# A change to a kernel

A Trainium2 kernel in Tile for eight cores. Each change is traced through the code before it is run; then its result is given, and at the end why.

## The inputs

From the reference program:

~~~python
D_MODEL = 2048
BATCH = 1
SEQ = 256
DEPTH = 2
HEAD_DIM = 64
A_Q_HEADS = D_MODEL // (2 * HEAD_DIM)
A_KV_HEADS = 2
A_WINDOW = 128
B_HEADS = D_MODEL // (2 * HEAD_DIM)
C_HEADS = D_MODEL // HEAD_DIM
C_PAIRS = ((128, 1), (512, 4), (2048, 16))
BLOCK = 128
D_FF = ((8 * D_MODEL // 3 + 255) // 256) * 256
N_EVEN = (DEPTH + 1) // 2
N_ODD = DEPTH // 2
EVEN_IN = (A_Q_HEADS + 2 * A_KV_HEADS + 3 * B_HEADS) * HEAD_DIM
EVEN_OUT = (A_Q_HEADS + B_HEADS) * HEAD_DIM
ODD_IN = 3 * C_HEADS * HEAD_DIM
ODD_OUT = C_HEADS * HEAD_DIM
RMS_EPS = 1e-6
kernel_name = 'hybrid_swa_sink_stickbreak_dilated'
_drawn_inputs = setup_float32
def setup_float32(seed: int = 0) -> dict:
    key = jax.random.key(0)
    ks = jax.random.split(key, 15)
    def normal(k, shape, scale):
        return jax.random.normal(k, shape, jnp.float32) * scale
    out_scale = (2.0 * DEPTH) ** -0.5
    return {
        'x': normal(ks[0], (BATCH, SEQ, D_MODEL), 1.0),
        'attn_norm': 1.0 + normal(ks[1], (DEPTH, D_MODEL), 0.1),
        'ffn_norm': 1.0 + normal(ks[2], (DEPTH, D_MODEL), 0.1),
        'even_w_in': normal(ks[3], (N_EVEN, D_MODEL, EVEN_IN), D_MODEL ** -0.5),
        'even_q_norm': 1.0 + normal(ks[4], (N_EVEN, HEAD_DIM), 0.1),
        'even_k_norm': 1.0 + normal(ks[5], (N_EVEN, HEAD_DIM), 0.1),
        'even_sinks': normal(ks[6], (N_EVEN, A_Q_HEADS), 0.5),
        'even_w_out': normal(ks[7], (N_EVEN, EVEN_OUT, D_MODEL), EVEN_OUT ** -0.5 * out_scale),
        'odd_w_in': normal(ks[8], (N_ODD, D_MODEL, ODD_IN), D_MODEL ** -0.5),
        'odd_q_norm': 1.0 + normal(ks[9], (N_ODD, HEAD_DIM), 0.1),
        'odd_k_norm': 1.0 + normal(ks[10], (N_ODD, HEAD_DIM), 0.1),
        'odd_w_out': normal(ks[11], (N_ODD, ODD_OUT, D_MODEL), ODD_OUT ** -0.5 * out_scale),
        'ffn_w_gate': normal(ks[12], (DEPTH, D_MODEL, D_FF), D_MODEL ** -0.5),
        'ffn_w_up': normal(ks[13], (DEPTH, D_MODEL, D_FF), D_MODEL ** -0.5),
        'ffn_w_down': normal(ks[14], (DEPTH, D_FF, D_MODEL), D_FF ** -0.5 * out_scale),
    }
def setup_float32(seed=0):
    import zlib
    import numpy as np
    out = dict(_drawn_inputs(seed))
    spreads = {}
    factors = {'even_q_norm': 6.21,
     'even_k_norm': 5.646,
     'even_sinks': 23.683,
     'odd_q_norm': 4.162,
     'odd_k_norm': 4.096}
    for name, (base, spread) in spreads.items():
        noise = np.random.default_rng([zlib.crc32(name.encode()), seed]).standard_normal(out[name].shape)
        drawn = base * np.exp(spread * noise) if base else spread * noise
        out[name] = __import__('jax').numpy.asarray(drawn.astype(out[name].dtype))
    for name, factor in factors.items():
        out[name] = (out[name] * factor).astype(out[name].dtype)
    return out
def setup_inputs():
    return {k: jnp.asarray(v).astype(jnp.bfloat16) for k, v in setup_float32(0).items()}
~~~

## The kernel

This version passes the check below. Parts that the changes do not touch are left out, as marked.

~~~python
import numpy as np
import ml_dtypes
from concourse import mybir
import concourse.bass as bass
A = mybir.AluOpType
F = mybir.ActivationFunctionType
AX = mybir.AxisListType
BF = mybir.dt.bfloat16
F32 = mybir.dt.float32
ALL = ("core_a", "core_b", "hbm")
LEADS = {'w10': 36.2, 'wA0': 36.6, 'B1': 17.5, 'x': -21.4, 'gu10': 17.9, 'A0': 6.7, 'qkvB': 2.5, 'gu01': -29.2, 'dn01': 38.0, 'w00': -26.0, 'load': 1.3, 'wA1': 3.3, 'A1': -4.4, 'B0': 55.7, 'w11': 22.3, 'gu00': -24.9, 'qk11': 15.1, 'qk10': 47.2, 'w01': 22.4, 'dn11': -27.2, 'dn00': 45.5, 'gu11': 13.0, 'dn10': 15.9}
GROUPS = [list(range(8))]
NEG = -1.0e30
FLIGHT = 2.2
SLOTS = 16
EPS = 1e-6
def input_shard_spec():
    return {
        "ffn_norm": (None, ALL),
        "even_sinks": (None, ALL),
        "even_w_out": (None, None, ALL),
        "odd_w_out": (None, None, ALL),
        "ffn_w_gate": (None, None, ALL),
        "ffn_w_up": (None, None, ALL),
        "ffn_w_down": (None, None, ALL),
    }
# ... lines 27 to 48 left out
def kernel(tc, ins, outs):
# ... lines 50 to 53 left out
    tfd = nc.inline_tensor(tf, name="tabf")
    tbd = nc.inline_tensor(tb, name="tabb")
    tsd = nc.inline_tensor(ts, name="tabs")
    import contextlib
    es = contextlib.ExitStack()
    with es:
        wp = es.enter_context(tc.sbuf_pool(name="wp", bufs=1))
        cp = es.enter_context(tc.sbuf_pool(name="cp", bufs=1))
        ap_ = es.enter_context(tc.sbuf_pool(name="ap", bufs=1))
        sp = es.enter_context(tc.sbuf_pool(name="sp", bufs=2))
        pm = es.enter_context(tc.psum_pool(name="pm", bufs=2))
        pq = es.enter_context(tc.psum_pool(name="pq", bufs=2))
        def mm(s):
            return pm.tile([128, 512], F32, name="mm", tag=f"mm{s}")
        def sm(s, dt=F32):
            return pq.tile([128, 512 if dt == F32 else 1024], dt, name="sm", tag=f"sm{s}")
        def scr(s, tag, shape, dt, bufs=1):
            return sp.tile(shape, dt, name=tag, tag=f"{tag}{s}", bufs=bufs)
        wq = []
        def wdma(o, i, us, ahead=FLIGHT):
            d = nc.sync.dma_start(out=o, in_=i)
            total = 0.0
            for e, t in reversed(wq):
                total += t
                if total >= ahead:
                    tc.add_manual_dep(
# ... lines 80 to 86 left out
        xr = [ap_.tile([128, 2048], BF, name=f"xr{s}", tag=f"big{s}") for s in range(2)]
        for k in range(2):
            nc.sync.dma_start(out=xr[0][:, k * 1024:(k + 1) * 1024], in_=x[0, 0:128, k * 1024:(k + 1) * 1024])
        tabb = cp.tile([128, 384], BF, name="tabb_s")
        nc.scalar.dma_start(out=tabb[:, 0:128], in_=tbd[:, 0:128])
        grow = cp.tile([32, 128], BF, name="grow")
        nc.vector.memset(grow[:], 0.0)
        gk = cp.tile([32, 128], BF, name="gk")
# ... lines 95 to 97 left out
            nc.gpsimd.dma_start(out=gk[n:n + 1, 0:64], in_=ins[nm][0:1, :])
        sink = cp.tile([128, 2], BF, name="sink")
        nc.gpsimd.dma_start(out=sink[:], in_=ins["even_sinks"][0, :].partition_broadcast(128))
        nc.scalar.preload_act_table_set("natural_log_exp_and_others")
        wi = ins["even_w_in"]
        wAB = wp.tile([128, 16, 768], BF, name="wAB", tag="wq")
        wA = wAB[:].rearrange("p c n -> p (c n)")[:, 0:4096].rearrange("p (c n) -> p c n", c=16)
        wB = wAB[:].rearrange("p c n -> p (c n)")[:, 4096:4096 + 6144].rearrange("p (c n) -> p c n", c=16)
        def rows(src):
            return src.rearrange("(c p) n -> p c n", p=128)
        def icol(w, off, n, k0=0, k1=16):
            return rows(w[0, k0 * 128:k1 * 128, bass.ds(off, n)])
        kvoff = nc.sync.snap((pid // 4) * 64)
        for k0 in (0, 8):
            k1 = k0 + 8
            wdma(wA[:, k0:k1, 0:128], icol(wi, pid * 128, 128, k0, k1), 1.45, 3.0)
            wdma(wA[:, k0:k1, 128:192], icol(wi, kvoff + 1024, 64, k0, k1), 0.73, 3.0)
            wdma(wA[:, k0:k1, 192:256], icol(wi, kvoff + 1152, 64, k0, k1), 0.73, 3.0)
            if k0 == 0:
                nc.sync.dma_start(out=xr[1][:], in_=x[0, 128:256, :])
        slp = cp.tile([128, 6], F32, name="slp")
        nc.sync.dma_start(out=slp[:], in_=tsd[bass.ds(pid, 1), :].squeeze(0).partition_broadcast(128))
        nc.sync.dma_start(out=tabb[:, 128:384], in_=tbd[:, 128:384])
        for k0, k1, j in [(k0, k0 + 4, j) for k0 in range(0, 16, 4) for j in range(2)] + [(0, 8, 2), (8, 16, 2)]:
            wdma(wB[:, k0:k1, j * 128:(j + 1) * 128], icol(wi, pid * 128 + (1280 + 1024 * j), 128, k0, k1), 0.182 * (k1 - k0), 3.0)
        xo = ap_.tile([128, 2, 256], BF, name="xo", tag="xb0")
        nc.sync.dma_start(out=xo[:], in_=x[0, :, bass.ds(pid * 256, 256)].rearrange("(b t) f -> t b f", t=128))
        for l in range(2):
            nc.sync.dma_start(out=grow[16 + 2 * l:18 + 2 * l, :], in_=ins["ffn_norm"][l, :].rearrange("(c p) -> c p", p=128))
        nc.sync.dma_start(out=grow[20:22, :], in_=ins["attn_norm"][1, bass.ds(pid * 256, 256)].rearrange("(c p) -> c p", p=128))
        mcd = cp.tile([128, 256], F32, name="mcd")
        nc.sync.dma_start(out=mcd[:], in_=tfd[:, :])
        gu_w = {}
        wd = [None, None]
        def load_wo(l):
            wo = wp.tile([128, 16, 256], BF, name=f"wo{l}", tag="wo")
            src = ins["even_w_out" if l == 0 else "odd_w_out"]
            for q in range(8):
                wdma(wo[:, 2 * q:2 * q + 2, :], rows(src[0, q * 256:(q + 1) * 256, :]), 0.4)
            return wo
        wo0 = load_wo(0)
        def load_gu(l, fc):
            f0, f1 = ((0, 384), (384, 704))[fc]
            for t, nm in (("g", "ffn_w_gate"), ("u", "ffn_w_up")):
                tag = t + ((("a", "a"), ("c", "a"))[l][t == "u"] if fc == 0 else "b")
                w = wp.tile([128, 16, f1 - f0], BF, name=f"{t}{l}{fc}", tag=tag)
                gu_w[l, fc, t] = w
                for k0 in range(0, 16, 2):
                    wdma(w[:, k0:k0 + 2, :], rows(ins[nm][l, k0 * 128:(k0 + 2) * 128, f0:f1]), (0.6, 0.5)[fc])
        def load_down(l):
            ts_ = [wp.tile([128, 5120 if i else 6144], BF, name=f"wd{l}{i}", tag=(f"wd{i}", ("ga", "uc")[i])[l]) for i in range(2)]
            wd[l] = [ts_[k // 3][:, (k % 3) * 2048:(k % 3 + 1) * 2048].rearrange("p (r f) -> p r f", r=8) for k in range(5)]
            wh = ts_[1][:, 4096:5120]
            wd[l].append(wh)
            w = ins["ffn_w_down"][l, :, :].rearrange("(r k) f -> k r f", k=704)
            for k in range(5):
                for q in range(0, 8, 2):
                    wdma(wd[l][k][:, q:q + 2, :], w[k * 128:(k + 1) * 128, q:q + 2, :], 0.4)
            for h in range(2):
                o = wh[64 * h:64 * h + 64, :]
                if l == 0:
                    wdma(o.rearrange("p (r f) -> p r f", r=8), w[640:704, :, h * 128:(h + 1) * 128], 0.75)
                else:
                    wdma(o.rearrange("p (r f) -> p r f", r=4), w[640:704, h::2, :], 0.4)
        load_gu(0, 0)
        load_gu(0, 1)
        load_down(0)
        ident = tabb[:, 0:128]
        negmask = tabb[:, 128:256].unsqueeze(1).to_broadcast([128, 2, 128])
        negtri = tabb[:, 256:384]
        dist = cp.tile([128, 256], BF, name="dist")
        nc.gpsimd.iota(dist[:], pattern=[[-1, 256]], base=128, channel_multiplier=1, allow_small_or_imprecise_dtypes=True)
        negones = cp.tile([128, 128], BF, name="negones")
        nc.vector.memset(negones[:], -1.0)
        onesf = cp.tile([128, 128], F32, name="onesf")
        nc.vector.memset(onesf[:], 1.0)
        ones1 = cp.tile([128, 1], BF, name="ones1")
        nc.vector.memset(ones1[:], 1.0)
        eyef = cp.tile([128, 128], F32, name="eyef")
        nc.gpsimd.tensor_copy(eyef[:], ident)
        gT = cp.tile([128, 16], F32, name="gT")
        gO = cp.tile([128, 6], F32, name="gO")
        gqk = cp.tile([128, 2], F32, name="gqk")
        qz = [cp.tile([128, 2, 2, 128], BF, name=f"qz{j}") for j in range(2)]
        for s in range(2):
            for j in range(2):
                nc.gpsimd.memset(qz[j][:, s], 0.0)
        biasA = cp.tile([128, 2, 256], F32, name="biasA")
        biasC = cp.tile([128, 4, 256], F32, name="biasC")
        nsink = cp.tile([128, 2], F32, name="nsink")
        x0T = ap_.tile([128, 2, 256], F32, name="x0T", tag="xres")
        def slope_bias(bias, n, off, msk):
            for h in range(n):
                nc.gpsimd.tensor_scalar(out=bias[:, h, :], in0=dist[:], scalar1=slp[:, off + h:off + h + 1], scalar2=None, op0=A.mult)
                if msk is not None:
                    nc.gpsimd.tensor_tensor(out=bias[:, h, :], in0=bias[:, h, :], in1=msk, op=A.add)
                    continue
                for step, base in ((-1, 128), (1, -1)):
                    nc.gpsimd.affine_select(out=bias[:, h, :], in_=bias[:, h, :], pattern=[[step, 256]], compare_op=A.is_ge, fill=NEG,
                                            base=base, channel_multiplier=-step)
        tasks = []
        stage = ["x"]
        class Task:
            def __init__(self, eng, dur, fn, deps, at):
                self.eng, self.dur, self.fn, self.at = eng, dur, fn, at
                self.bump = 50.0 if eng == "P" and dur < 0.1 else 0.0
                self.stage = "load" if eng == "Q" else stage[0]
                self.deps = [d for d in deps if d is not None]
                self.succ = []
                self.idx = len(tasks)
                self.start = None
                for d in self.deps:
                    d.succ.append(self)
                tasks.append(self)
        def T(eng, dur, fn, *deps, at=0.0):
            return Task(eng, dur, fn, deps, at)
        def load(us, *deps):
            q = T("Q", us, None, *deps, *stream[-1:])
            stream.append(q)
            return T("X", 0.35, None, q)
        def arrive(us, fn, first, *deps):
            e = T("X", 0, fn, first, *deps) if fn is not None else None
            q = T("Q", us, None, T("X", 0.9, None, first))
            q.bump = 1000.0
            return T("X", 0.7, None, q, e)
        stream = []
        def hand_off(a, b):
            return 0.0 if a.eng in "XQ" or b.eng in "XQ" or (a.eng == b.eng == "P") else 0.13 if a.eng == b.eng else 0.2
        def plan():
            for t in reversed(tasks):
                t.path = t.dur + max([hand_off(t, u) + u.path for u in t.succ], default=0.0)
            free = {"P": 0.0, "D": 0.0, "A": 0.0, "Q": 0.0}
            for t in tasks:
                t.lead = LEADS.get(t.stage, 0.0) + t.bump
            todo = list(tasks)
            order = []
            while todo:
                best = None
                cands = {}
                for t in todo:
                    if any(d.start is None for d in t.deps):
                        continue
                    ready = max([t.at] + [d.start + d.dur + hand_off(d, t) for d in t.deps])
                    st = max(ready, free.get(t.eng, 0.0))
                    cands.setdefault(t.eng, []).append((st, t))
                for eng, cs in cands.items():
                    if eng == "X":
                        st, t = min(cs, key=lambda c: (c[0], c[1].idx))
                    else:
                        s0 = min(c[0] for c in cs)
                        st, t = max((c for c in cs if c[0] <= s0 + 0.02), key=lambda c: (c[1].path + c[1].lead, -c[1].idx))
                    if best is None or st < best[0]:
                        best = (st, t)
                st, t = best
                t.start = st
                if t.eng in free:
                    free[t.eng] = st + t.dur
                todo.remove(t)
                order.append(t)
            return order
        def run():
            order = plan()
            pe = 10.5
            for t in order:
                if t.eng == "P":
                    if t.start - pe > 0.5 and t.start < 50.0:
                        fill(max(1, int((t.start - pe - 0.2) / 0.27)))
                    pe = t.start + t.dur
                if t.fn is not None:
                    t.fn()
        wt = ap_.tile([128, 512], BF, name="warm", tag="xb1")
        nc.vector.memset(wt[:], 0.0)
        def fill(n):
            pw = mm(1)
            for i in range(n):
                nc.tensor.matmul(pw[:, :], lhsT=wt[:, 0:128], rhs=wt[:], start=True, stop=True)
        def small(s, n, nm):
            return scr(s, nm, [128, n], F32, 2)
        def rsqrt(s, out, v, n, nm):
            lv = small(s, 8, "l" + nm)
            nc.scalar.activation(out=lv[:, 0:n], in_=v, func=F.Ln)
            nc.scalar.activation(out=out, in_=lv[:, 0:n], func=F.Exp, scale=-0.5)
        streams = []
        def hold(cc, after):
            if after is not None:
                tc.add_manual_dep(
                    cc.barrier_signals[0], after.ins.name,
                    mybir.DependencyInfo(mybir.DependencyClass.Sync, mybir.DependencyReason.DATA),
                    reason="the ready signal is not urgent")
        def gather(st, src, dst, after=None):
            streams.append(st)
            with tc.collective(replica_groups=GROUPS, shared_outs=[dst], sems=SLOTS if st == "a0" else 1, stream=(st, len(streams))) as cc:
                hold(cc, after)
                inc = cc.remote_dma_broadcast_einops(dst, src, remote_sem=cc.sems[-1], repeat="R p f -> S p R f")
                cc.wait_inc(cc.sems[-1], inc, acquire=[dst])
        def alltoall(st, src, dst):
            with tc.collective(replica_groups=GROUPS, shared_outs=[dst], sems=1, stream=st) as cc:
                inc = cc.remote_dma_broadcast_einops(dst, src, remote_sem=cc.sems[0], rearrange="R p S f -> S p R f")
                cc.wait_inc(cc.sems[0], inc, acquire=[dst])
        N = 0.000513
        class NS:
            pass
        Rb = cp.tile([128, 256], F32, name="Rb")
        xT2 = ap_.tile([128, 16, 256], BF, name="xT2", tag="P")
        rr, vv, evv = [None, None], [None, None], [None, None]
        t_small = T("X", 0, None, at=12.3)
        def f_gT1():
            f_gT1.pt = sm(0, BF)
            nc.tensor.transpose(f_gT1.pt[:, 0:16], grow[0:16, :], ident[0:16, 0:16])
        t = T("P", 0.05, f_gT1, t_small)
        t_gT = T("D", 0.08, lambda: nc.vector.tensor_copy(gT[:], f_gT1.pt[:, 0:16]), t)
        def f_gk1():
            nc.vector.tensor_copy(gk[:, 64:128], gk[:, 0:64])
        def f_gk2():
            f_gk2.pt = sm(0, BF)
            nc.tensor.transpose(f_gk2.pt[:, 0:32], gk[:, :], ident[0:32, 0:32])
        def f_gk3():
            gkt = cp.tile([128, 4], F32, name="gkt")
            nc.vector.tensor_copy(gkt[:], f_gk2.pt[:, 0:4])
            for l in range(2):
                nc.vector.scalar_tensor_tensor(out=gqk[:, l:l + 1], in0=gkt[:, 2 * l:2 * l + 1], scalar=0.125,
                                               in1=gkt[:, 2 * l + 1:2 * l + 2], op0=A.mult, op1=A.mult)
        t = T("D", 0.08, f_gk1, T("X", 0, None, at=17.0))
        t = T("P", 0.05, f_gk2, t)
        t_gqk = T("D", 0.35, f_gk3, t)
        def f_cA():
            nc.gpsimd.tensor_scalar(out=nsink[:], in0=sink[:], scalar1=-1.0, scalar2=None, op0=A.mult)
            slope_bias(biasA, 2, 0, None)
        t_cA = T("X", 3.2, f_cA, at=20.7)
        t_cC = T("X", 10, lambda: slope_bias(biasC, 4, 2, mcd[:]), at=50.0)
        def xprep(s, arr):
            q = NS()
            def squares(k):
                if k == 0:
                    q.ssx = small(s, 2, "ssx")
                junk = scr(s, "sc", [128, 1024], BF)
                nc.scalar.activation(out=junk[:], in_=xr[s][:, k * 1024:(k + 1) * 1024], func=F.Square, accum_out=q.ssx[:, k:k + 1])
            def tr(g):
                q.pt = q.__dict__.setdefault("pts", {})
                q.pts[g] = sm(s, BF)
                for k in range(4):
                    c = 4 * g + k
                    nc.tensor.transpose(q.pts[g][:, k * 128:(k + 1) * 128], xr[s][:, c * 128:(c + 1) * 128], ident)
            def ev(g):
                nc.vector.tensor_tensor(
                    out=xT2[:, 4 * g:4 * g + 4, s * 128:(s + 1) * 128], in0=q.pts[g][:, 0:512].rearrange("p (c t) -> p c t", c=4),
                    in1=gT[:, 4 * g:4 * g + 4].unsqueeze(2).to_broadcast([128, 4, 128]), op=A.mult)
            def vn():
                s1 = small(s, 1, "s1")
                nc.vector.tensor_tensor(out=s1[:], in0=q.ssx[:, 0:1], in1=q.ssx[:, 1:2], op=A.add)
                norm_v(s, s1)
            evs, sqs = [], []
            for g in range(4):
                t = T("P", 0.27, lambda g=g: tr(g), arr[g // 2], t_small, evs[g - 2] if g >= 2 else None)
                evs.append(T("D", 0.61, lambda g=g: ev(g), t, t_gT))
            for k in range(2):
                sqs.append(T("A", 1.05, lambda k=k: squares(k), arr[k], *sqs))
            t = T("D", 0.4, vn, sqs[1])
            t_r = T("A", 0.33, lambda: norm_r(s), t)
            return evs, t_r
        def norm_v(s, ssum):
            v = small(s, 1, "v")
            nc.vector.tensor_scalar(out=v[:], in0=ssum[:], scalar1=1.0 / 2048, scalar2=EPS, op0=A.mult, op1=A.add)
            e = small(s, 1, "ev")
            nc.vector.tensor_scalar(out=e[:], in0=v[:], scalar1=EPS, scalar2=None, op0=A.mult)
            vv[s], evv[s] = v, e
        def norm_r(s):
            r = small(s, 1, "r")
            rsqrt(s, r[:], vv[s][:], 1, "r")
            rr[s] = r
        t_ev, t_r = [None, None], [None, None]
        t_in = T("X", 0, None, at=11.88)
        wAt = [load(2.92, t_in)]
        x1a = load(1.55)
        wAt.append(load(2.92))
        load(0.25)
        wBt = [load(1.46) for k in range(4)]
        wVt = [load(1.46) for k in range(2)]
        t_xo = load(0.36)
        load(0.4)
        wo0t = load(3.2)
        tw0 = {(fc, n): [load((1.2, 1.0)[fc]) for k in range(4)] for fc in range(2) for n in "gu"}
        t_wd0 = [[load(1.6) for k in range(n)][-1] for n in (3, 3)]
        xa = [T("X", 0, None, at=12.3), T("X", 0, None, at=13.1)]
        t_ev[0], t_r[0] = xprep(0, xa)
        t_ev[1], t_r[1] = xprep(1, [x1a, x1a])
        dg = ap_.tile([128, 256], F32, name="dgr", tag="xa1")
        sr = NS()
        def f_dg(s):
            nc.vector.tensor_scalar(out=dg[:, s * 128:(s + 1) * 128], in0=eyef[:], scalar1=rr[s][:], scalar2=None, op0=A.mult)
        def f_rb():
            sr.p = sm(1)
            nc.tensor.matmul(sr.p[:, 0:256], lhsT=onesf[:], rhs=dg[:], start=True, stop=True)
        td = [T("D", 0.2, lambda s=s: f_dg(s), t_r[s]) for s in range(2)]
        t = T("P", 0.6, f_rb, *td)
        t_Rb = T("A", 0.27, lambda: nc.scalar.copy(Rb[:], sr.p[:, 0:256]), t)
        def softattn(s, smm, vs, bias, neg_sink, dst, ready, t_bias, t_v, prev=None):
            nb = s + 1
            nk = nb * 128
            q = NS()
            def f_S():
                q.S = sm(s)
                q.Sv = q.S[:, 0:2 * nk].rearrange("p (h k) -> p h k", h=2)
                for h in range(2):
                    pairs = smm(h)
                    for i, (lh, rh) in enumerate(pairs):
                        nc.tensor.matmul(q.Sv[:, h, :], lhsT=lh, rhs=rh, start=(i == 0), stop=(i == len(pairs) - 1))
            def f_ttr():
                q.sc = scr(s, "sc", [128, 2, 256], F32)
                q.nm = small(s, 2, "nm")
                for h in range(2):
                    nc.vector.tensor_tensor_reduce(
                        out=q.sc[:, h, 0:nk], in0=q.Sv[:, h, :], in1=bias[:, h, 256 - nk:256], scale=-1.0,
                        scalar=-NEG if neg_sink is None else neg_sink[:, h:h + 1], op0=A.add, op1=A.min, accum_out=q.nm[:, h:h + 1])
                if neg_sink is not None:
                    q.es = small(s, 2, "es")
                    nc.vector.tensor_tensor(out=q.es[:], in0=q.nm[:], in1=neg_sink[:], op=A.subtract)
            def f_exp():
                q.p = scr(s, "p", [128, 2, 256], BF)
                q.den = small(s, 2, "den")
                for h in range(2):
                    nc.scalar.activation(out=q.p[:, h, 0:nk], in_=q.sc[:, h, 0:nk], func=F.Exp, bias=q.nm[:, h:h + 1], scale=-1.0,
                                         accum_out=q.den[:, h:h + 1])
                if neg_sink is not None:
                    q.ee = small(s, 2, "ee")
                    nc.scalar.activation(out=q.ee[:], in_=q.es[:], func=F.Exp)
            def f_pn():
                if neg_sink is not None:
                    nc.vector.tensor_tensor(out=q.den[:], in0=q.den[:], in1=q.ee[:], op=A.add)
                rd = small(s, 2, "rd")
                nc.vector.reciprocal(rd[:], q.den[:])
                q.pn = scr(s, "pn", [128, 2, 256], BF)
                for h in range(2):
                    nc.vector.tensor_scalar(out=q.pn[:, h, 0:nk], in0=q.p[:, h, 0:nk], scalar1=rd[:, h:h + 1], scalar2=None, op0=A.mult)
            def f_tr():
                q.pt = sm(s, BF)
                for h in range(2):
                    for b in range(nb):
                        i = h * nb + b
                        nc.tensor.transpose(q.pt[:, i * 128:(i + 1) * 128], q.pn[:, h, b * 128:(b + 1) * 128], ident)
            def f_pT():
                q.pT = scr(s, "pT", [128, 512], BF)
                nc.vector.tensor_copy(q.pT[:, 0:2 * nk], q.pt[:, 0:2 * nk])
            def f_pv():
                q.po = sm(s)
                for h in range(2):
                    for b in range(nb):
                        i = h * nb + b
                        nc.tensor.matmul(q.po[64 * h:64 * h + 64, 0:128], lhsT=vs(b, h), rhs=q.pT[:, i * 128:(i + 1) * 128],
                                         start=(b == 0), stop=(b == nb - 1))
            p = prev or NS()
            g = lambda n: getattr(p, n, None)
            n1 = len(smm(0)) if neg_sink is None else 2
            t = T("P", 2 * n1 * nk * N, f_S, *ready, g("ttr"))
            q.ttr = T("D", (0.53, 0.8)[s] + (0.1 if neg_sink is not None else 0), f_ttr, t, t_bias, g("exp"))
            q.exp = T("A", (0.8, 1.0)[s] + (0.1 if neg_sink is not None else 0), f_exp, q.ttr, g("pn_"))
            q.pn_ = T("D", (0.55, 0.62)[s] + (0.2 if neg_sink is not None else 0), f_pn, q.exp, g("tr"))
            q.tr = T("P", (0.13, 0.27)[s], f_tr, q.pn_)
            q.pT_ = T("D", (0.2, 0.33)[s], f_pT, q.tr, g("pv"))
# ... lines 457 to 459 left out
        kA = [ap_.tile([128, 256], BF, name=f"kA{i}", tag=f"kA{i}") for i in range(2)]
        kB = ap_.tile([128, 256], BF, name="kB", tag="kB")
        qA = [ap_.tile([128, 256], BF, name=f"qA{s}", tag=f"qA{s}") for s in range(2)]
        vA = [ap_.tile([128, 64], BF, name=f"vA{s}", tag=f"vA{s}") for s in range(2)]
        vB = [ap_.tile([128, 128], BF, name=f"vB{s}", tag=f"vB{s}") for s in range(2)]
        osA = ap_.tile([128, 256], BF, name="osA", tag="osA")
        osB = [ap_.tile([128, 128], BF, name=f"osB{s}", tag=f"osB{s}") for s in range(2)]
        def attnA(s, first):
            stage[0] = f"A{s}"
            q = NS()
            def f_mm(k0):
                if k0 == 0:
                    q.ps = sm(s)
                for c in range(k0, k0 + 8):
                    nc.tensor.matmul(q.ps[:, 0:256], lhsT=xT2[:, c, s * 128:(s + 1) * 128], rhs=wA[:, c, :], start=(c == 0), stop=(c == 15))
            def f_sq():
                q.sq = scr(s, "sq", [128, 512], F32)
                nc.scalar.activation(out=q.sq[:, 0:192], in_=q.ps[:, 0:192], func=F.Square)
            def f_v():
                ss = small(s, 8, "ss")
                nc.vector.tensor_reduce(out=ss[:, 0:3], in_=q.sq[:, 0:192].rearrange("p (h d) -> p h d", h=3), axis=AX.X, op=A.add)
                q.vq = small(s, 8, "vq")
                nc.vector.tensor_scalar(out=q.vq[:, 0:3], in0=ss[:, 0:3], scalar1=1.0 / 64, scalar2=evv[s][:], op0=A.mult, op1=A.add)
            def f_rs():
                q.rs = small(s, 8, "rs")
                rsqrt(s, q.rs[:, 0:3], q.vq[:, 0:3], 3, "q")
            def f_qk():
                q.qk = scr(s, "gg", [128, 3, 2, 64], F32)
                nc.vector.tensor_tensor(out=q.qk[:], in0=q.ps[:, 0:192].rearrange("p (h d) -> p h d", h=3).unsqueeze(2).to_broadcast([128, 3, 2, 64]),
                                        in1=q.rs[:, 0:3].unsqueeze(2).unsqueeze(3).to_broadcast([128, 3, 2, 64]), op=A.mult)
            def f_tr():
                q.pt = sm(s)
                for j in range(3):
                    nc.tensor.transpose(q.pt[:, j * 128:(j + 1) * 128], q.qk[:, j, :, :].rearrange("p a d -> p (a d)"), eyef[:])
            t_ = slice(s * 128, (s + 1) * 128)
            def f_qhi():
                nc.scalar.activation(out=qA[s][:], in_=q.pt[:, 0:256], func=F.Copy, scale=gqk[:, 0:1])
            def f_q():
                g = gqk[:, 0:1]
                nc.vector.scalar_tensor_tensor(out=qA[s][64:128, :], in0=q.pt[64:128, 0:256], scalar=g[64:128, :],
                                               in1=qA[s][64:128, :], op0=A.mult, op1=A.subtract)
# ... lines 501 to 517 left out
        oAt = ap_.tile([128, 2, 8, 128], BF, name="oA", tag="big0")
        oA = [oAt[:, s, :, :] for s in range(2)]
        oBt = ap_.tile([128, 2, 8, 128], BF, name="oB", tag="big1")
# ... lines 521 to 523 left out
        def f_B(k0):
            if k0 == 0:
                psB.extend(mm(0) for j in range(2))
            for c in range(k0, k0 + 2):
                for j in range(2):
                    nc.tensor.matmul(psB[j][:, 0:256], lhsT=wB[:, c, j * 128:(j + 1) * 128], rhs=xT2[:, c, :], start=(c == 0), stop=(c == 15))
        def f_Bv(k0):
            if k0 == 0:
                psB.extend(mm(1) for j in range(2))
            for c in range(k0, k0 + 4):
                for s in range(2):
                    nc.tensor.matmul(psB[2 + s][:, 0:128], lhsT=xT2[:, c, s * 128:(s + 1) * 128], rhs=wB[:, c, 256:384],
                                     start=(c == 0), stop=(c == 15))
        prev = None
        for k in range(8):
            stage[0] = "qkvB"
            prev = T("P", 1024 * N, lambda k=k: f_B(2 * k), wBt[k // 2], prev, t_ev[0][k // 2], t_ev[1][k // 2])
        t_Bqk = prev
# ... lines 542 to 544 left out
        def f_qB(h):
            hp = slice(64 * h, 64 * h + 64)
            nc.vector.scalar_tensor_tensor(
                out=qz[1][hp, :, h, :], in0=psB[0][hp, 0:256].rearrange("p (s t) -> p s t", s=2), scalar=0.125,
                in1=Rb[hp, :].rearrange("p (s t) -> p s t", s=2), op0=A.mult, op1=A.mult)
# ... lines 550 to 553 left out
        def attnB(s, a):
            stage[0] = f"B{s}"
            nb = s + 1
            n = 2 * nb * 128
            q = NS()
            q2 = qz[1][:, s].rearrange("p h t -> p (h t)")
            def zmm(ps, b, stop):
                o = ps[:, b * 256:(b + 1) * 256]
                diag = b == nb - 1
                nc.tensor.matmul(o, lhsT=kB[:, b * 128:(b + 1) * 128], rhs=q2, start=True, stop=stop and not diag)
                if diag:
                    nc.tensor.matmul(o.rearrange("p (h t) -> p h t", h=2), lhsT=ident, rhs=negmask, start=False, stop=stop)
            def f_z():
                q.z = mm(s)
                for b in range(nb):
                    zmm(q.z, b, True)
            def f_l():
                az = scr(s, "sc", [128, 512], F32)
                nc.scalar.activation(out=az[:, 0:n], in_=q.z[:, 0:n], func=F.Abs)
                q.ez = scr(s, "gg", [128, 512], F32)
                nc.scalar.activation(out=q.ez[:, 0:n], in_=az[:, 0:n], func=F.Exp, scale=-1.0)
                nc.scalar.activation(out=q.ez[:, 0:n], in_=q.ez[:, 0:n], func=F.Ln, bias=1.0)
            def f_spl():
                q.spl = scr(s, "sq", [128, 512], F32)
                nc.vector.scalar_tensor_tensor(out=q.spl[:, 0:n], in0=q.z[:, 0:n], scalar=0.0, in1=q.ez[:, 0:n], op0=A.max, op1=A.add)
            def f_hi():
                q.hi = scr(s, "p", [128, 512], BF)
                nc.vector.tensor_copy(q.hi[:, 0:n], q.spl[:, 0:n])
            def f_lo():
                q.lo = scr(s, "pn", [128, 512], BF)
                nc.vector.tensor_tensor(out=q.lo[:, 0:n], in0=q.spl[:, 0:n], in1=q.hi[:, 0:n], op=A.subtract)
            def f_W():
                q.W = sm(s)
                for b in range(nb):
                    o = q.W[:, b * 256:(b + 1) * 256]
                    zmm(q.W, b, False)
                    for t in (q.hi, q.lo):
                        nc.tensor.matmul(o, lhsT=negtri, rhs=t[:, b * 256:(b + 1) * 256], start=False, stop=(b == nb - 1 and t is q.lo))
                    if b < nb - 1:
                        for t in (q.hi, q.lo):
                            nc.tensor.matmul(o, lhsT=negones[:], rhs=t[:, n - 256:n], start=False, stop=(t is q.lo))
            def f_w():
                q.w = scr(s, "pT", [128, 512], BF)
                nc.scalar.activation(out=q.w[:, 0:n], in_=q.W[:, 0:n], func=F.Exp)
            def f_pv():
                q.po = sm(s)
                for h in range(2):
                    for b in range(nb):
                        nc.tensor.matmul(q.po[64 * h:64 * h + 64, 0:128], lhsT=vB[b][:, 64 * h:64 * h + 64],
                                         rhs=q.w[:, b * 256 + h * 128:b * 256 + (h + 1) * 128], start=(b == 0), stop=(b == nb - 1))
            t = T("P", (0.27, 0.4)[s], f_z, *tq, t_vB[0] if s else None)
            t = T("A", (1.15, 1.8)[s], f_l, t, a.exp)
            t = T("D", (0.34, 0.6)[s], f_spl, t)
# ... lines 607 to 615 left out
        def f_w1():
            w_.w1 = wp.tile([128, 16, 768], BF, name="w1", tag="wq")
            for k0, j in [(k0, j) for k0 in range(0, 16, 2) for j in range(2)] + [(k0, 2) for k0 in range(0, 16, 2)]:
                wdma(w_.w1[:, k0:k0 + 2, j * 256:(j + 1) * 256], icol(ins["odd_w_in"], pid * 256 + 2048 * j, 256, k0, k0 + 2), 0.4)
# ... lines 620 to 622 left out
        def f_cx1():
            cx.p2 = sm(1, BF)
            nc.tensor.transpose(cx.p2[:, 0:32], grow[:, :], ident[0:32, 0:32])
        def f_cx3():
            cx.p = sm(0, BF)
            for b in range(2):
                for c in range(2):
                    nc.tensor.transpose(cx.p[:, (c * 2 + b) * 128:(c * 2 + b + 1) * 128], xo[:, b, c * 128:(c + 1) * 128], ident)
        t = T("P", 0.05, f_cx1, t_xo)
        t_gO = T("D", 0.07, lambda: nc.vector.tensor_copy(gO[:], cx.p2[:, 16:22]), t)
        t = T("P", 0.27, f_cx3, t_xo)
        t_x0T = T("A", 0.5, lambda: nc.scalar.copy(x0T[:], cx.p[:, 0:512].rearrange("p (c t) -> p c t", c=2)), t)
        def wout0A(s):
            q = NS()
            t_ = slice(s * 128, (s + 1) * 128)
            def f(cc):
                if cc == 0:
                    q.ps = mm(s)
                for R in range(8):
                    nc.tensor.matmul(q.ps[:, cc * 128:(cc + 1) * 128], lhsT=wo0[:, R, cc * 128:(cc + 1) * 128],
                                     rhs=oA[s][:, R, :], start=(R == 0), stop=(R == 7))
# ... lines 644 to 648 left out
        for s in range(2):
            stage[0] = f"wA{s}"
            t_xA.append(wout0A(s))
        xgt = {}
        def pre_gain(s, res, gcol, *deps):
            def f():
                xgt[s] = scr(s, "qk1", [128, 2, 128], F32)
                nc.vector.tensor_tensor(out=xgt[s][:], in0=res(), in1=gO[:, gcol:gcol + 2].unsqueeze(2).to_broadcast([128, 2, 128]), op=A.mult)
            return T("D", 0.34, f, t_gO, *deps)
        def send_x(s, src, res, gcol, out, *deps, blocks=None):
            q = NS()
            def f_pay(cs):
                if 0 in cs:
                    q.pay = sp.tile([128, 256], BF, name="pay", tag=f"pay{s}", bufs=1)
                for c in cs:
                    nc.vector.scalar_tensor_tensor(out=q.pay[:, c * 128:(c + 1) * 128], in0=src(c),
                                                   scalar=gO[:, gcol + c:gcol + c + 1], in1=xgt[s][:, c, :], op0=A.mult, op1=A.add)
            def f_xn():
                out.t = ap_.tile([128, 2, 128], F32, name=out.tag, tag=out.tag)
                for c in range(2):
                    nc.vector.tensor_tensor(out=out.t[:, c, :], in0=src(c), in1=res()[:, c, :], op=A.add)
            def f_sq():
                q.sq = scr(s, "sqx", [128, 2, 128], BF)
                nc.scalar.activation(out=q.sq[:], in_=out.t[:], func=F.Square)
            def f_ss():
                q.pss = sm(s)
                for c in range(2):
                    nc.tensor.matmul(q.pss[:, 0:1], lhsT=q.sq[:, c, :], rhs=ones1[:], start=(c == 0), stop=(c == 1))
            def f_p2():
                q.p2 = sp.tile([128, 2], BF, name="pay2", tag=f"pay2{s}", bufs=1)
                nc.vector.tensor_copy(q.p2[:, 0:1], q.pss[:, 0:1])
                nc.vector.tensor_tensor(out=q.p2[:, 1:2], in0=q.pss[:, 0:1], in1=q.p2[:, 0:1], op=A.subtract)
            def f_x():
                q.xG = ap_.tile([128, 8, 256], BF, name=f"xG{s}", tag=f"xG{s}")
                q.sG = ap_.tile([128, 8, 2], BF, name=f"sG{s}", tag=f"sG{s}")
                streams.append(s)
                with tc.collective(replica_groups=GROUPS, shared_outs=[q.xG[:], q.sG[:]], sems=2, stream=("x", len(streams))) as cc:
                    i0 = cc.remote_dma_broadcast_einops(q.xG[:], q.pay[:], remote_sem=cc.sems[0], repeat="R p f -> S p R f")
                    i1 = cc.remote_dma_broadcast_einops(q.sG[:], q.p2[:], remote_sem=cc.sems[1], repeat="R p f -> S p R f")
                    cc.wait_inc(cc.sems[0], i0, acquire=[q.xG[:]])
                    cc.wait_inc(cc.sems[1], i1, acquire=[q.sG[:]])
            def f_v():
                s8 = small(s, 1, "s8")
                q.arrived = nc.vector.tensor_reduce(out=s8[:], in_=q.sG[:], axis=AX.XY, op=A.add)
                norm_v(s, s8)
            if blocks is None:
                pay = T("D", 0.45, lambda: f_pay((0, 1)), *deps)
                out.task = T("D", 0.4, f_xn, *deps)
            else:
                pay = None
                for c in range(2):
# ... lines 700 to 708 left out
        def Res(tag):
            o = NS()
            o.tag = tag
            return o
        def wout(s, parts, tw):
            q = NS()
            def f(cc, p):
                if cc == 0 and p == 0:
                    q.ps = [mm(s), sm(s)] if len(parts) > 1 else [mm(s)] * 2
                ch = parts[p][0][1]()
                o = q.ps[cc][:, cc * 128:(cc + 1) * 128] if len(parts) == 1 else q.ps[cc][:, 0:128]
                for i, (lh, rh) in enumerate(ch):
                    nc.tensor.matmul(o, lhsT=lh[:, cc * 128:(cc + 1) * 128], rhs=rh,
                                     start=(p == 0 and i == 0), stop=(p == len(parts) - 1 and i == len(ch) - 1))
            t = None
            for p, (c, dep) in enumerate(parts):
                for cc in range(2):
                    t = T("P", c[0] * 128 * N, lambda cc=cc, p=p: f(cc, p), dep, t, tw)
            q.t = t
            q.src = lambda c: q.ps[c][:, c * 128:(c + 1) * 128] if len(parts) == 1 else q.ps[c][:, 0:128]
            return q
        def gu(s, l, fc, xs, tw, ag, before=None):
            w = (384, 320)[fc]
            q = NS()
            def f_mm(nm, k0):
                if k0 == 0:
                    setattr(q, nm, mm(s))
                ps, wt_ = getattr(q, nm), gu_w[l, fc, nm]
                for k in range(k0, k0 + 4):
                    nc.tensor.matmul(ps[:, 0:w], lhsT=xs.xG[:, k // 2, (k % 2) * 128:(k % 2 + 1) * 128], rhs=wt_[:, k, :],
                                     start=(k == 0), stop=(k == 15))
            def f_gr():
                q.gr = scr(s, "sc", [128, 384], F32)
                nc.vector.tensor_scalar(out=q.gr[:, 0:w], in0=q.g[:, 0:w], scalar1=rr[s][:], scalar2=-80.0, op0=A.mult, op1=A.max)
            def f_sg():
                q.t = t = scr(s, "sq", [128, 384], F32)
                nc.scalar.activation(out=t[:, 0:w], in_=q.gr[:, 0:w], func=F.Exp, scale=-1.0)
                nc.scalar.activation(out=t[:, 0:w], in_=t[:, 0:w], func=F.Ln, bias=1.0)
                nc.scalar.activation(out=t[:, 0:w], in_=t[:, 0:w], func=F.Exp, scale=-1.0)
            def f_gg():
                q.gg = scr(s, "gg", [128, 512], F32)
                nc.vector.tensor_tensor(out=q.gg[:, 0:w], in0=q.gr[:, 0:w], in1=q.t[:, 0:w], op=A.mult)
            def f_ac():
                q.ac = scr(s, "ac", [128, 384], BF)
                nc.vector.scalar_tensor_tensor(out=q.ac[:, 0:w], in0=q.u[:, 0:w], scalar=rr[s][:], in1=q.gg[:, 0:w], op0=A.mult, op1=A.mult)
            def f_tr():
                q.pt = sm(s, BF)
                for j in range(3 - fc):
                    nc.tensor.transpose(q.pt[:, j * 128:(j + 1) * 128], q.ac[:, j * 128:(j + 1) * 128], ident)
                if fc == 1:
                    for h in range(2):
                        nc.tensor.transpose(q.pt[64 * h:64 * h + 64, 256:384], q.ac[:, 256:320], ident)
            def f_cp():
                q.aT = ap_.tile([128, 384], BF, name=f"aT{s}{fc}", tag=f"aT{s}{fc}")
                nc.vector.tensor_copy(q.aT[:], q.pt[:, 0:384])
            def f_ag():
                gather(f"s{s}{fc}", q.aT[:], actG[s][:, fc], after=xs.arrived)
            t = xs.x
            for k in range(4):
                t = T("P", 4 * w * N, lambda k=k: f_mm("g", 4 * k), t, tw[0][k])
            b = before or NS()
            g = lambda n: getattr(b, n, None)
            d = q.gr_ = T("D", 0.5, f_gr, t, xs.r, g("gg_"))
# ... lines 772 to 782 left out
        def f_ag(l, s):
            pool, tag = (ap_, "P") if s == 0 else (wp, ("uc", "wq")[l])
            actG[s] = pool.tile([128, 2, 8, 384], BF, name=f"actG{l}{s}", tag=tag)
        def down0(s, gs, tw):
            q = NS()
            q.ps = [None, None]
            def f(fc, c, h):
                if fc == 0 and h == 0:
                    q.ps[c] = mm(s)
                kt = [(R, j) for R in range(4 * h, 4 * h + 4) for j in range(3 - fc)]
                for R, j in kt:
                    nc.tensor.matmul(q.ps[c][:, 0:128], lhsT=wd[0][3 * fc + j][:, R, c * 128:(c + 1) * 128],
                                     rhs=actG[s][:, fc, R, j * 128:(j + 1) * 128],
                                     start=(fc == 0 and h == 0 and (R, j) == kt[0]), stop=(fc == 1 and h == 1 and (R, j) == kt[-1]))
            def f_half():
                for R in range(8):
                    for c in range(2):
                        hp = slice(64 * c, 64 * c + 64)
                        nc.tensor.matmul(q.ps[c][:, 0:128], lhsT=wd[0][5][hp, R * 128:(R + 1) * 128], rhs=actG[s][hp, 1, R, 256:384],
                                         start=False, stop=False)
            t = None
            for c in range(2):
                for h in range(2):
                    t = T("P", 12 * 0.072, lambda c=c, h=h: f(0, c, h), gs[0].x, tw[0], gs[1].ac_ if c else gs[1].gr_, t)
            t = T("P", 8 * 0.075, f_half, gs[1].x, tw[1], t)
            q.t = []
# ... lines 809 to 813 left out
        k1 = [ap_.tile([128, 256], BF, name=f"k1{i}", tag=f"k1{i}") for i in range(2)]
        v1 = [ap_.tile([128, 256], BF, name=f"v1{s}", tag=f"v1{s}") for s in range(2)]
        os1 = [ap_.tile([128, 256], BF, name=f"os1{s}", tag=f"os1{s}") for s in range(2)]
        def attn1(s, xs, first):
            q = NS()
            def f_mm(k0):
                if k0 == 0:
                    q.ps = mm(s)
                for k in range(k0, k0 + 4):
                    nc.tensor.matmul(q.ps[:, :], lhsT=xs.xG[:, k // 2, (k % 2) * 128:(k % 2 + 1) * 128], rhs=w_.w1[:, k, 0:512],
                                     start=(k == 0), stop=(k == 15))
            def f_vm(k0):
                if k0 == 0:
                    q.pv = mm(s)
                for k in range(k0, k0 + 8):
                    nc.tensor.matmul(q.pv[:, 0:256], lhsT=xs.xG[:, k // 2, (k % 2) * 128:(k % 2 + 1) * 128], rhs=w_.w1[:, k, 512:768],
                                     start=(k == 0), stop=(k == 15))
            def f_sq():
                q.sq = scr(s, "sq", [128, 512], F32)
                nc.scalar.activation(out=q.sq[:], in_=q.ps[:, :], func=F.Square)
            def f_v():
                ss = small(s, 8, "ss")
                nc.vector.tensor_reduce(out=ss[:], in_=q.sq[:].rearrange("p (h d) -> p h d", h=8), axis=AX.X, op=A.add)
                q.vq = small(s, 8, "vq")
                nc.vector.tensor_scalar(out=q.vq[:], in0=ss[:], scalar1=1.0 / 64, scalar2=evv[s][:], op0=A.mult, op1=A.add)
            def f_rs():
                q.rs = small(s, 8, "rs")
                rsqrt(s, q.rs[:], q.vq[:], 8, "q")
            def f_qk():
                q.qk = scr(s, "qk1", [128, 8, 64], BF)
                nc.vector.tensor_tensor(out=q.qk[:], in0=q.ps[:, :].rearrange("p (h d) -> p h d", h=8),
                                        in1=q.rs[:].unsqueeze(2).to_broadcast([128, 8, 64]), op=A.mult)
            def f_tr():
                q.pt = sm(s, BF)
                for j in range(4):
                    nc.tensor.transpose(q.pt[:, j * 128:(j + 1) * 128], q.qk[:, 2 * j:2 * j + 2, :].rearrange("p h d -> p (h d)"), ident)
            def f_q(hp):
                for h in range(2):
                    pp = slice(64 * h, 64 * h + 64)
                    nc.vector.tensor_scalar(out=qz[hp][pp, s, h, :], in0=q.pt[pp, hp * 128:(hp + 1) * 128], scalar1=gqk[pp, 1:2],
                                            scalar2=None, op0=A.mult)
# ... lines 855 to 878 left out
            def f_x(hp):
                if hp == 0:
                    q.oG = ap_.tile([128, 2, 8, 128], BF, name=f"oG{s}", tag=f"big{s}")
                gather(f"s{s}{hp}", os1[s][:, hp * 128:(hp + 1) * 128], q.oG[:, hp], after=xs.arrived)
# ... lines 883 to 887 left out
        def down1(s, gs, tw, res, pieces):
            q = NS()
            w = 256 // pieces
            def f(fc, R0, n, cs):
                if fc == 0 and R0 == 0:
                    q.X = [mm(s), sm(s)][:pieces]
                for R in range(R0, R0 + n):
                    for j in range(3 - fc):
                        for c in cs:
                            nc.tensor.matmul(q.X[c][:, 0:w], lhsT=actG[s][:, fc, R, j * 128:(j + 1) * 128],
                                             rhs=wd[1][3 * fc + j][:, R, c * w:(c + 1) * w],
                                             start=(fc == 0 and R == 0 and j == 0), stop=(fc == 1 and R == 7 and j == 1))
            def f_half():
                q.Y = mm(s)
                for i in range(4):
                    for c, h in [(0, 0), (0, 1)] + [(1, 0)] * (pieces - 1):
                        hp = slice(64 * h, 64 * h + 64)
                        n = 256 if h else w
                        nc.tensor.matmul((q.X[c], q.Y)[h][:, 0:n], lhsT=actG[s][hp, 1, 2 * i + h, 256:384],
                                         rhs=wd[1][5][hp, i * 256 + c * w:i * 256 + c * w + n],
                                         start=(h == 1 and i == 0), stop=(h == 1 and i == 3))
            def f_res():
                nc.vector.tensor_tensor(out=res.t[:], in0=res.t[:], in1=q.Y[:, 0:256], op=A.add)
            def f_y(c):
                if c == 0:
                    q.y = [ap_.tile([128, w], BF, name=f"y{s}{i}", tag=f"y{s}{i}") for i in range(pieces)]
                nc.vector.tensor_tensor(out=q.y[c][:], in0=q.X[c][:, 0:w], in1=res.t[:, c * w:(c + 1) * w], op=A.add)
            def f_o(c):
                if c == 0:
                    q.yG = ap_.tile([128, 8, 256], BF, name=f"yG{s}", tag=f"xG{s}")
                gather(f"s{s}0", q.y[c][:], q.yG[:, :, c * w:(c + 1) * w])
                if c == pieces - 1:
                    nc.sync.dma_start(out=out[0, s * 128:(s + 1) * 128, :].rearrange("t (r f) -> t r f", r=8), in_=q.yG[:])
            t = None
            for R in range(0, 8, 2):
                t = T("P", 6 * 256 * N, lambda R=R: f(0, R, 2, range(pieces)), gs[0].x, tw, gs[1].gr_, t)
            t = T("P", 4 * 256 * N, f_half, t, gs[1].x, gs[1].ac_, last[-1] if last else None)
            d = T("D", 0.34, f_res, t, res.task)
            last.append(t)
# ... lines 927 to 933 left out
        def res_tok(s, x3):
            q = NS()
            def f_tr():
                q.pt = sm(s)
                for c in range(2):
                    nc.tensor.transpose(q.pt[:, c * 128:(c + 1) * 128], x3.t[:, c, :], eyef[:])
            def f_cp():
                q.t = ap_.tile([128, 256], F32, name=f"x3t{s}", tag=f"xb{s}")
                nc.vector.tensor_copy(q.t[:], q.pt[:, 0:256])
            t = T("P", 0.27, f_tr, x3.task)
            q.task = T("D", 0.34, f_cp, t)
            return q
        xs0, xs1, xs2, gus, x1, x2, x3, att = ([None, None] for _ in range(8))
        for s in range(2):
            stage[0] = f"w0{s}"
            wo = wout(s, [((8, lambda s=s: [(wo0[:, 8 + R, :], oB[s][:, R, :]) for R in range(8)]), t_oB[s])], wo0t)
            x1[s] = Res(f"xa{s}")
# ... lines 951 to 954 left out
        for s in range(2):
            stage[0] = f"w0{s}"
            wo, res, pg, src = xs0[s]
            xs0[s] = send_x(s, src, res, 0, x1[s], wo.t, pg)
# ... lines 959 to 961 left out
        for s in range(2):
            stage[0] = f"gu0{s}"
            gus[s] = []
            for fc in range(2):
                gus[s].append(gu(s, 0, fc, xs0[s], [tw0[fc, "g"], tw0[fc, "u"]], t_ag[s], gus[s][-1] if fc else None))
        t_g10e = T("X", 0, lambda: load_gu(1, 0), t_wo1e, gus[0][0].last, gus[1][0].last)
        t_g11e = T("X", 0, lambda: load_gu(1, 1), gus[0][1].last, gus[1][1].last, t_g10e)
        dn0 = [None, None]
        for s in range(2):
            stage[0] = f"dn0{s}"
            dn0[s] = down0(s, gus[s], t_wd0)
            x2[s] = Res(f"xb{s}")
            pg = pre_gain(s, lambda s=s: x1[s].t[:], 4, x1[s].task)
            xs1[s] = send_x(s, lambda c, s=s: dn0[s].ps[c][:, 0:128], lambda s=s: x1[s].t[:], 4, x2[s], pg, blocks=dn0[s].t)
            stage[0] = f"qk1{s}"
            att[s] = attn1(s, xs1[s], att[0].kv if s else [])
            stage[0] = f"w1{s}"
            wo = wout(s, [((8, lambda s=s, c=c: [(w_.wo1[:, 2 * R + c, :], att[s].oG[:, c, R, :]) for R in range(8)]), att[s].x[c])
                          for c in range(2)], t_wo1)
# ... lines 981 to 983 left out
        t_wd1e = T("X", 0, lambda: load_down(1), *dn0[0].t, *dn0[1].t, t_g11e)
        tw1 = {(fc, n): [load((1.2, 1.0)[fc], t_g11e if fc else t_g10e) for k in range(4)] for fc in range(2) for n in "gu"}
        t_wd1 = [load(1.6, t_wd1e) for k in range(5)][-1]
        t_ag = [T("X", 0, lambda: f_ag(1, 0), *dn0[0].t), T("X", 0, lambda: f_ag(1, 1), att[0].last, att[1].last)]
        for s in range(2):
            stage[0] = f"gu1{s}"
            g1 = []
            for fc in range(2):
                g1.append(gu(s, 1, fc, xs2[s], [tw1[fc, "g"], tw1[fc, "u"]], t_ag[s], g1[-1] if fc else None))
            stage[0] = f"dn1{s}"
            down1(s, g1, t_wd1, res_tok(s, x3[s]), s + 1)
        with tc.manual_schedule(engines={mybir.EngineType.PE, mybir.EngineType.DVE, mybir.EngineType.Activation}):
            run()
~~~

## The check

Each version is built for the chip and then run in the instruction-level simulator with its race detector on. The run must end, and the outputs must be finite and agree with the reference within bounds. A version can fail by a data race, a semaphore race, a deadlock, NaN or inf, wrong values, a read of memory that it has not written, or a refusal by the build. The simulator fills memory that was never written with NaN and refuses most reads of bytes that still belong to an earlier tile. Tile gives a tile its slot at its first write; tiles of one tag take their slots in the order in which the code first writes them, while other ready work may be reordered; a deadlock over slots is found when the kernel is built. The race detector takes semaphore waits and drains, with what follows from them, as order. Queue order serves between TensorE's matmuls and transposes, except in the row-tile case below; on another engine it does not order a compute instruction's write after an earlier compute instruction's read, whatever the distance. It also counts as data races, when nothing orders them, two engines on one PSUM bank and 32-partition quadrant, reads included; two matmuls from different row tiles of one tiling mode into one bank and quadrant; and two Pool instructions in which different Q7 cores both read or both write the same 16 partitions, the cores being counted from each operand's start partition. A wait on an engine's compute instruction covers its earlier compute instructions. Most reads of SBUF or PSUM bytes last written under another tensor's name are refused, padding included.

## Change 1, to the kernel above

~~~diff
--- before.py
+++ after.py
@@ -260,15 +260,15 @@
             pe = 10.5
             for t in order:
                 if t.eng == "P":
-                    if t.start - pe > 0.5 and t.start < 50.0:
-                        fill(max(1, int((t.start - pe - 0.2) / 0.27)))
+                    if t.start - pe > 0.5 and (t.start < 50.0 or t.stage in ("w10", "gu10", "w11", "qk11")):
+                        fill(max(1, int((t.start - pe - 0.2) / 0.27)), 1 if t.start < 50.0 else 0)
                     pe = t.start + t.dur
                 if t.fn is not None:
                     t.fn()
         wt = ap_.tile([128, 512], BF, name="warm", tag="xb1")
         nc.vector.memset(wt[:], 0.0)
-        def fill(n):
-            pw = mm(1)
+        def fill(n, s):
+            pw = mm(s)
             for i in range(n):
                 nc.tensor.matmul(pw[:, :], lhsT=wt[:, 0:128], rhs=wt[:], start=True, stop=True)
         def small(s, n, nm):
~~~

### Trace

1. Hunks.
 - `run()`: the gap test also admits P tasks of stages w10, gu10, w11, qk11 at `t.start >= 50.0`; a second argument 0 goes to `fill` for those.
 - `fill(n, s)`: the PSUM tile is `mm(s)`, so tag mm0 for the late calls and mm1 for the early ones. The operands remain `wt`, a [128, 512] BF tile of pool `ap_` (bufs=1), tag "xb1".

2. Operands of the late fill. `pw[:, :]` is [128, 512] F32, 2 KiB, one bank. `lhsT=wt[:, 0:128]` and `rhs=wt[:]` are 128 partitions of bf16 with N=512. Each matmul has start and stop set. Shapes and engine are legal, and nothing reads `pw`, so no value depends on it.

3. Mm0 slots: can a late `pw` starve on two slots?
 - In gu10, `q.g` and `q.u` are both `mm(0)`. A fill before u makes the sequence g, pw, u. Then u needs g's slot or `pw`'s; g's printed reader `f_gr` needs only g's finished matmuls.
 - A fill while u is open makes pw take g's slot, again freed by `f_gr`.
 - In w10, `wout` with two parts holds one mm0 and one sm0, so one mm0 slot remains for pw.
 - The qk11 and w11 tasks use mm1, while pw takes mm0 from the other half. The complete interleaving depends on left-out lines, but no cycle shows here.

4. Who else owns tag "xb1"? `x2[s] = Res(f"xb{s}")` gives `x2[1].tag == "xb1"`. `f_xn` runs `out.t = ap_.tile([128, 2, 128], F32, name=out.tag, tag=out.tag)` and writes it on DVE. Both tiles are 1 KiB per partition. Later `res_tok(1, ...)` creates `x3t1` on "xb1" as well. With bufs=1 there is one slot, so `x2[1]` takes it only after every accessor of `wt` is finished.

5. Before the change, is the last fill earlier than that first write?
 - Old fills need `t.start < 50.0`. The modelled Q stream begins at 11.88.
 - The `load` durations up to `t_wd0` are 2.92 + 1.55 + 2.92 + 0.25 + 5.84 + 2.92 + 0.36 + 0.4 + 3.2 + 9.6 + 8.0 + 9.6 = 47.56, ending near 59.4 at the earliest.
 - `down0` needs `tw[0]`, the end of the first three wd0 loads (about 54.6 at the earliest), and its half part needs `tw[1]`, at 59.4 or later. So `x2[1]` is first written after all old fills, and the slot passes cleanly.

6. Where do the new fills fall?
 - qk11 is `attn1(1, xs1[1], ...)`, whose matmuls read `xs.xG`. That is received in `f_x` together with `sG`, sent from `q.p2`, which comes from `f_sq` reading `out.t`, that is `x2[1].t`. So PE tasks of qk11 follow the first write of `x2[1]`.
 - w11 depends on `att[1].x[c]`, later still. The gu10 tasks follow xs2[0], behind w10.
 - All start beyond 50, so the time clause does not exclude them.

7. Do gaps over 0.5 arise there? `arrive` adds 0.9, a transfer and 0.7 for each exchange, and w11 waits for a gather of half 1 while half 0 can be waiting on its own. The plan cannot be run in full because parts of `attn1` and `send_x` are left out. The stages named are those that wait on exchanges, so at least one fill is very likely, and one is enough.

8. One such fill, traced. `wt` now has an accessor on PE after `x2[1]`'s first write.
 - DVE's `f_xn` write waits for the slot, hence for that fill matmul.
 - The fill stands in PE's queue behind matmuls of qk11 or earlier layer-1 work. For w11, those need xs1[1], whose `sG` needs `f_sq` on `x2[1].t`, which needs `f_xn`.
 - `manual_schedule` covers PE, DVE and Activation, so the fill cannot move ahead of its place and `f_xn` cannot be passed on DVE.
 - The chain is: fill after w11/qk11 predecessors, after `x2[1]`, after release of `wt`, after fill. It closes.

9. Does a fill only in w10 or gu10 escape? DVE stops at `f_xn` of half 1, and everything traced behind it on DVE stops too. The w10 inputs need attention work of half 0 on DVE, much of it planned after dn01's end. A cycle is likely there also.

10. Could it instead be a stale read? That would need the slot to be handed over while a `wt` read is outstanding; the release waits for all accessors, so the wait comes first and the scheduler finds no progress.

11. Forecast: the late warm-up matmuls keep `wt` alive across its successor `x2[1]` on the single "xb1" slot, giving a slot deadlock found when the kernel is built. A stale read ranks second; a pass requires no late gap at all.

Verdict before the run: it deadlocks (chance of passing: 5 in 100).

### Result

The version deadlocked.

~~~text
concourse.bass_interp.DeadlockException: Deadlock detected!
Tile xG1_1911 (needed by I-1914, InstRemoteDMABroadcastHostgenTriggerAnt from kernel.py::685) is waiting for a slot of tag 'xG1' (without tag= or offset=, a tile's tag is its name) of pool 'ap' (bufs=1); all of that tag's slots are held by xG1_1505.
Tile sG1_1912 (needed by I-1914, InstRemoteDMABroadcastHostgenTriggerAnt from kernel.py::685) is waiting for a slot of tag 'sG1' (without tag= or offset=, a tile's tag is its name) of pool 'ap' (bufs=1); all of that tag's slots are held by sG1_1506.
Tile xb1_1465 (needed by I-1466, InstTensorTensor from kernel.py::669) is waiting for a slot of tag 'xb1' (without tag= or offset=, a tile's tag is its name) of pool 'ap' (bufs=1); all of that tag's slots are held by warm_252.
Tile yG0_2144 (needed by I-2146, InstRemoteDMABroadcastHostgenTriggerAnt from kernel.py::289) is waiting for a slot of tag 'xG0' of pool 'ap' (bufs=1); all of that tag's slots are held by xG0_1708.
If the tiles on a line above must be live at the same time, raise bufs= for their tag or give some of them another tag.
Core 0, ins I-1467, InstTensorTensor from kernel.py::669 deadlocked waiting for instruction I-1466, InstTensorTensor from kernel.py::669 to start in instruction I-1467
Core 0, ins I-1469, InstActivation from kernel.py::672 deadlocked waiting for instruction I-1467, InstTensorTensor from kernel.py::669 to complete in instruction I-1469
Core 0, ins I-1469, InstActivation from kernel.py::672 deadlocked waiting for instruction I-1466, InstTensorTensor from kernel.py::669 to complete in instruction I-1469
Core 0, ins I-1483, InstTensorScalarPtr from kernel.py::853 deadlocked waiting for instruction I-1467, InstTensorTensor from kernel.py::669 to start in instruction I-1483
Core 0, ins I-1484, InstTensorScalarPtr from kernel.py::853 deadlocked waiting for instruction I-1483, InstTensorScalarPtr from kernel.py::853 to start in instruction I-1484
[cut]
~~~

## Trying a fix

Steps 4 and 8 found it: `xb1_1465` for I-1466, `f_xn` at line 669, waits on `warm_252`, kept live by late fills reading `wt`. I-1467 onward and `xG1_1911` stand behind it. Fills need operands on no recycled slot; `negones` qualifies. The message is cut.

~~~diff
--- before.py
+++ after.py
@@ -266,10 +266,9 @@
                 if t.fn is not None:
                     t.fn()
-        wt = ap_.tile([128, 512], BF, name="warm", tag="xb1")
-        nc.vector.memset(wt[:], 0.0)
         def fill(n, s):
             pw = mm(s)
             for i in range(n):
-                nc.tensor.matmul(pw[:, :], lhsT=wt[:, 0:128], rhs=wt[:], start=True, stop=True)
+                nc.tensor.matmul(pw[:, :].rearrange("p (h t) -> p h t", h=4), lhsT=negones[:],
+                                 rhs=negones[:].unsqueeze(1).to_broadcast([128, 4, 128]), start=True, stop=True)
         def small(s, n, nm):
             return scr(s, nm, [128, n], F32, 2)
~~~

`negones` is a [128, 128] constant of pool `cp`, written once before any fill, so tag xb1 no longer has a reader from the fills. The broadcast operand has the form of `negmask`, gives 512 columns in one bank and needs no SBUF. Results stay finite and unread. The remaining risk is a second deadlock that the first hid: a late `pw` takes one of two mm0 slots, perhaps while both are held. Planned gaps make that unlikely, though left-out lines matter. Chance of passing: 85 in 100.

The patched version passed the check.

The run confirms that fills reading `negones` let the build end and the check pass; the patched version was not run on a chip. The patch cures the fault: the fills no longer read a tile of tag "xb1", and no order is added. The mm0 risk did not show. No overlap and no part of the change is given up, but the early fills now multiply minus ones too, which no run tested alone. Giving `wt` a tag of its own would also end the sharing, at the price of 1 KiB per partition; no run tried it.

## Why change 1 failed

The rule, from Tile: a slot is given at a tile's first write and is freed only once every accessor of the earlier tile in it has finished. So a reader of `wt` that stands on the PE behind work needing `x2[1]` waits for itself.

In the passing kernel `t.start < 50.0` ended the fills before `x2[1]` was written, so the slot of "xb1" passed on cleanly.

On a chip. The build stops while the instructions are being ordered, so no program exists and nothing reaches a chip.

The trace in hindsight. The forecast was right. Step 8, prepared by steps 4 and 6, decided it. Two steps go wrong in their reasons. Step 3 says that `f_gr` needs only g's finished matmuls, but its task also lists `xs.r` and the earlier chunk's `gg_`, and it reads `rr[s]`. Step 6 ties qk11's first matmuls to `x2[1]` because `xG` arrives together with `sG`; but `xG` is sent from `q.pay` and has its own `wait_inc`, and the wait for `sG` does not hold those matmuls, which read `xG` and not `sG`. They come after `f_ss` by the planned order instead, since `f_x` sends `q.p2` and so is emitted after `f_p2` and `f_ss`.

Step 7 was a guess, since the plan rests on left-out parts of `attn1` and `send_x`; the result settles that at least one late fill was emitted. The printed part of the message names the held tile `warm_252` but not the fill that keeps it, so which of the four stages supplied that fill is not shown. Step 9's likely cycle was not tested apart from step 8's. Step 3's open doubt about the mm0 slots is settled for this plan: the patched version passes with the same `mm(s)` calls.

To carry over. When a change adds later readers of a tile whose tag has one slot, find the next tile of that tag and check that every new reader can finish before its first write, which it cannot if it depends on that write through data or through the planned order of any engine.
